# A change to a kernel

A Trainium2 kernel in raw Bass. Each change is traced through the code before it is run; then its result is given, and at the end why.

## The inputs

From the reference program:

~~~python
D_MODEL = 1024
BATCH = 1
SEQ = 512
DEPTH = 2
ATT_HEAD_DIM = 64
ATT_DIM = D_MODEL // 2
ATT_HEADS = ATT_DIM // ATT_HEAD_DIM
Q_BLOCK = 128
CONV_DIM = D_MODEL // 2
CONV_WIDTH = 3
POOL_WINDOWS = (2, 4, 8, 16)
N_POOL_GROUPS = len(POOL_WINDOWS)
POOL_DIM = D_MODEL // 2
POOL_GROUP_DIM = POOL_DIM // N_POOL_GROUPS
N_BRANCHES = 3
BRANCH_DIM = D_MODEL // 2
IN_COLS = 3 * ATT_DIM + 3 * CONV_DIM + POOL_DIM + N_BRANCHES * D_MODEL
PEER_HEADS = 8
N_KEYS = 128
N_EXPERTS = N_KEYS * N_KEYS
PEER_QUERY_DIM = 256
PEER_HALF_DIM = PEER_QUERY_DIM // 2
PEER_TOPK = 16
PEER_TOKEN_CHUNK = 128
PLE_DIM = 256
RMS_EPS = 1e-6
kernel_name = "hybrid_stickbreak_conv_pool_peer"
_drawn_inputs = setup_inputs
def setup_inputs(seed: int = 0) -> dict:
    key = jax.random.key(seed)
    ks = jax.random.split(key, 20)
    def nrm(k, shape, scale):
        return jax.random.normal(k, shape, jnp.float32) * scale
    return {
        "x": nrm(ks[0], (BATCH, SEQ, D_MODEL), 1.0),
        "p": nrm(ks[1], (DEPTH, BATCH, SEQ, PLE_DIM), 1.0),
        "norm_mix": 1.0 + nrm(ks[2], (DEPTH, D_MODEL), 0.02),
        "w_in": nrm(ks[3], (DEPTH, D_MODEL, IN_COLS), D_MODEL ** -0.5),
        "q_norm": 1.0 + nrm(ks[4], (DEPTH, ATT_HEAD_DIM), 0.02),
        "k_norm": 1.0 + nrm(ks[5], (DEPTH, ATT_HEAD_DIM), 0.02),
        "conv_w": nrm(ks[6], (DEPTH, CONV_WIDTH, CONV_DIM), CONV_WIDTH ** -0.5),
        "pool_w": nrm(ks[7], (DEPTH, N_POOL_GROUPS, POOL_GROUP_DIM, POOL_GROUP_DIM), POOL_GROUP_DIM ** -0.5),
        "pool_scale": 1.0 + nrm(ks[8], (DEPTH, POOL_DIM), 0.02),
        "w_branch": nrm(ks[9], (DEPTH, N_BRANCHES, BRANCH_DIM, D_MODEL), BRANCH_DIM ** -0.5),
        "w_out": nrm(ks[10], (DEPTH, D_MODEL, D_MODEL), D_MODEL ** -0.5),
        "norm_ffn": 1.0 + nrm(ks[11], (DEPTH, D_MODEL), 0.02),
        "w_query": nrm(ks[12], (DEPTH, D_MODEL, PEER_HEADS * PEER_QUERY_DIM), D_MODEL ** -0.5),
        "sub_keys": nrm(ks[13], (DEPTH, PEER_HEADS, 2, N_KEYS, PEER_HALF_DIM), PEER_HALF_DIM ** -0.5),
        "expert_u": nrm(ks[14], (DEPTH, N_EXPERTS, D_MODEL), D_MODEL ** -0.5),
        "expert_v": nrm(ks[15], (DEPTH, N_EXPERTS, D_MODEL), PEER_HEADS ** -0.5),
        "norm_ple": 1.0 + nrm(ks[16], (DEPTH, D_MODEL), 0.02),
        "w_ple_gate": nrm(ks[17], (DEPTH, D_MODEL, D_MODEL), D_MODEL ** -0.5),
        "w_ple_proj": nrm(ks[18], (DEPTH, PLE_DIM, D_MODEL), PLE_DIM ** -0.5),
    }
def setup_inputs(seed=0):
    import zlib
    import numpy as np
    out = dict(_drawn_inputs(seed))
    spreads = {}
    factors = {'q_norm': 4.365, 'k_norm': 4.07, 'pool_scale': 2.696, 'norm_ple': 32.829}
    for name, (base, spread) in spreads.items():
        noise = np.random.default_rng([zlib.crc32(name.encode()), seed]).standard_normal(out[name].shape)
        drawn = base * np.exp(spread * noise) if base else spread * noise
        out[name] = __import__('jax').numpy.asarray(drawn.astype(out[name].dtype))
    for name, factor in factors.items():
        out[name] = (out[name] * factor).astype(out[name].dtype)
    return out
~~~

## The kernel

This version passes the check below. Parts that the changes do not touch are left out, as marked.

~~~python
import concourse.bass as bass
from concourse import mybir
from contextlib import ExitStack, contextmanager
P = 128
D, SEQ, DEPTH = 1024, 512, 2
DC = D // P
DH, SCALE_ROOT = 64, 8.0
NBLK = SEQ // P
PAIRS = 4
GROUPS = 4
NB = 3
HP, NK, TOPK = 16, 128, 16
# ... lines 13 to 15 left out
RING, RAW, AHEAD = 8, 4, 4
EG = 4
NG = NK // EG
MT = 3
M = MT * P
# ... lines 21 to 61 left out
NTB = M // TB
QUADS = M // 4
HOT_END = HOT_E + QUADS * 2 // 3
HOT_PARTS = ((HOT_E, (EARLY * EG - HOT_E) // 8), (EARLY * EG, (HOT_END - EARLY * EG) // 8))
assert TB // 4 == DC and HOT_END < EXP_TAIL < LAST_T and (POOL_E - AHEAD) % 8 == 0
def quads_at(e):
# ... lines 68 to 74 stand in the diff
        self.eng, self.sem, self.base, self.k, self.passed = eng, sem, 0, 0, passed
    def link(self, ins, apart=False):
        self.k += 1
        ins.then_inc(self.sem, 1)
        self.eng.wait_ge(self.sem, self.base + self.k)
        if apart:
            self.eng.sem_inc(self.passed, 1)
# ... lines 82 to 89 left out
def trunk_kernel(nc, xT, stream, keys, vec, out):
# ... lines 91 to 100 left out
    def sb(name, off, shape, dt=f32):
        return nc.alloc_sbuf_tensor_at(name, shape, dt, offset=off)
    KB = 1024
    o_h, o_c, o_raw, o_ring, o_x = area(16 * KB), area(4 * KB), area(16 * KB), area(64 * KB), area(32 * KB)
    o_r, o_t, o_b = area(32 * KB), area(19 * KB), area(24 * KB)
# ... lines 106 to 114 left out
    iota = sb("iota", o_c + 2560, [P, NK])
# ... lines 116 to 135 left out
    attSl, attSh = packed("attSl", o_r + 5 * KB, f32r), packed("attSh", o_r + 10 * KB, f32r)
    qb = sb("qb", o_r + 24 * KB, [P, SEQ])
    kb = sb("kb", o_r + 26 * KB, [P, SEQ])
    vb = sb("vb", o_r + 28 * KB, [P, NBLK, P])
    vT = sb("vT", o_r + 30 * KB, [P, SEQ])
    qrs = sb("qrs", o_r + 15 * KB, [P, SEQ])
    ksq = sb("ksq", o_r + 17 * KB, [P, SEQ])
    ccb = sb("ccb", o_r + 19 * KB, [P, SEQ])
    uc = sb("uc", o_t, [P, 2 + SEQ])
    pw = sb("pw", o_t + 2112, [P, 5, 16 + SEQ])
    pfirst = sb("pfirst", o_t + 2112 + 10560, [P, 16])
    pv = sb("pv", o_r + 15 * KB, [P, SEQ])
    ph = sb("ph", o_r + 30 * KB, [P, SEQ], f32r)
    pl = sb("pl", o_r + 17 * KB, [P, SEQ], f32r)
    BR = sb("BR", o_b, [P, NB, GROUPS, SEQ])
# ... lines 151 to 163 stand in the diff
    eqi = sb("eqi", o_r + 8 * KB, [P, PH, TOPK, TOPK])
    cand2 = sb("cand2", o_r, [P, PH, TOPK * TOPK])
    o_s = o_r + 16 * KB
    hv = sb("hv", o_s, [P, HP, TOPK])
    hx = sb("hx", o_s + KB, [P, HP, TOPK], u32)
    hxf = sb("hxf", o_s + 2 * KB, [P, HP, TOPK])
    tv = sb("tv", o_s + 3 * KB, [P, PH, TOPK])
    tx = sb("tx", o_s + 3 * KB + 512, [P, PH, TOPK], u32)
    txa = sb("txa", o_s + 4 * KB, [P, 2, PH, TOPK], u32)
    txf = sb("txf", o_s + 5 * KB, [P, 2, PH, TOPK])
# ... lines 174 to 181 stand in the diff
    cell = [sb(f"cell{i}", o_r + 512 * i, [P, PH, TOPK]) for i in range(4)]
    celli = [sb(f"celli{i}", o_r + 2 * KB + 512 * i, [P, PH, TOPK], u32) for i in range(2)]
    tail_h = sb("tail_h", o_t + 36 * KB + 512, [P, SLOTS], u32)
    tail_v = sb("tail_v", o_t + 37 * KB, [P, SLOTS], u32)
    tail_g = sb("tail_g", o_t + 37 * KB + 512, [P, SLOTS])
    ah = sb("ah", o_r, [P, 2, EG, M], f32r)
    al = sb("al", o_r + 12 * KB, [P, 2, EG, M], f32r)
    af = sb("af", o_r + 24 * KB, [P, EG, M])
    gb = sb("gb", o_t, [P, 2, NTB, EG * TB])
    eb = sb("eb", o_t + 12 * KB, [P, 2, EG, M])
# ... lines 192 to 194 left out
    aval = sb("aval", o_x + 24 * KB + 512, [P, 2, 4])
    vout = sb("vout", o_r, [P, MT, D])
    ge = sb("ge", o_t + 16 * KB, [P, 2, SEQ])
# ... lines 198 to 204 stand in the diff
        x_in, vec_in, keys_in, out_done = [sem("x_in0"), sem("x_in1")], sem("vec_in"), sem("keys_in"), sem("out_done")
        raw_in = [sem(f"raw_in{i}") for i in range(RAW)]
        hi_split = sem("hi_split")
# ... lines 208 to 225 left out
        z_ready, abs_ready, ln_ready, sp_ready = sem("z_ready"), sem("abs_ready"), sem("ln_ready"), sem("sp_ready")
        sp_masked, arg_ready, w_ready, w_masked = sem("sp_masked"), sem("arg_ready"), sem("w_ready"), sem("w_masked")
        sp_hi, sp_lo, signs_ready = sem("sp_hi"), sem("sp_lo"), sem("signs_ready")
# ... lines 229 to 237 stand in the diff
        gate_in = [sem("gate_in0"), sem("gate_in1")]
        early_in, early_out = [sem("early_in0"), sem("early_in1")], [sem("early_out0"), sem("early_out1")]
        a_ready, ah_ready, al_ready = sem("a_ready"), sem("ah_ready"), sem("al_ready")
        exp_ready, dve_step, pool_step = sem("exp_ready"), sem("dve_step"), sem("pool_step")
        block = ctx.enter_context(nc.Block())
        def apart(eng):
            eng.sem_inc(passed, 1)
# ... lines 245 to 275 left out
        def _(pool):
# ... lines 277 to 294 left out
            def gather_squares(o):
                pool.wait_ge(sq_ready, o * DC + 2)
                pool.tensor_tensor(sqs[:, :], sq[:, 0, :], sq[:, 1, :], ALU.add).then_inc(sq_used, 2)
                for c in range(2, DC - 1):
                    pool.wait_ge(sq_ready, o * DC + c + 1)
                    pool.wait_ge(sq_used, 2 + o * DC + c)
                    pool.tensor_tensor(sqs[:, :], sqs[:, :], sq[:, c % 2, :], ALU.add).then_inc(sq_used, 1)
            gather_squares(0)
            with pool.Fori(0, DEPTH) as l:
# ... lines 304 to 314 left out
                def split(k, i=0):
                    n = l * T + i * 8 + k
                    pool.wait_ge(hi_split, n + 1)
                    pool.tensor_tensor(lo[k % RING][:, :], raw[k % RAW][:, :], hi[k % RING][:, :].bitcast(f32),
                                       ALU.subtract).then_inc(lo_split, 1)
# ... lines 320 to 324 left out
                def cells(q):
# ... lines 326 to 336 left out
                for u in range(2):
                    pool.wait_ge(early_out[u], 16 + (l + 1) * (NK * 8))
# ... lines 339 to 347 left out
        def _(act):
# ... lines 349 to 355 left out
            def split(l, k, i=0):
# ... lines 357 to 360 left out
                act.activation(hi[k % RING][:, 0:w], raw[k % RAW][:, 0:w], ACT.Copy).then_inc(hi_split, 1)
# ... lines 362 to 370 left out
            def round_h(l, k, c):
                gain = vt[:, bass.ds(l * (3 * DC) + C_GAIN + k * DC + c, 1)]
                act.activation(xh[:, c, :], hT[:, c, :], ACT.Copy, scale=gain).then_inc(xh_ready, 1)
# ... lines 374 to 386 left out
            act.activation(tri_r[:, :], negtri[:, :], ACT.Copy).then_inc(signs_ready, 1)
            act.activation(ones_r[:, :], negones[:, :], ACT.Copy).then_inc(signs_ready, 1)
            with act.Fori(0, DEPTH) as l:
                root(l, 0)
                with act.Fori(0, PAIRS) as b:
# ... lines 392 to 406 left out
                    for h in range(2):
# ... lines 408 to 416 left out
                        for i, s in enumerate(reversed(range(NBLK))):
                            act.wait_ge(sp_masked, a + i + 1)
                            act.activation(attSh[s][:, :], attS[s][:, :], ACT.Copy).then_inc(sp_hi, 1)
                        split(l, 7 if h == 0 else 9, b)
                        if h:
                            act.wait_ge(pooled, l * PAIRS + b + 1)
                            act.activation(ph[:, :], pv[:, :], ACT.Copy).then_inc(pooled_hi, 1)
# ... lines 424 to 437 left out
                for j in range(NB):
# ... lines 439 to 442 left out
                    for c in range(GROUPS):
                        if j == 0:
                            act.wait_ge(x_read, l * X_READ + (NB - 1) * (DC - 1) + c + 1)
                        act.activation(brh[:, j % 2, c, :], BR[:, j, c, :], ACT.Copy).then_inc(br_hi, 1)
# ... lines 447 to 449 left out
                for m in range(DC):
# ... lines 451 to 453 left out
                    act.activation(mh[:, m, :], G3[:, 0, m, :], ACT.Copy).then_inc(mix_hi, 1)
# ... lines 455 to 457 left out
                    round_h(l, 1, m)
                    square(l, 1, m)
                act.wait_ge(tile_done, RING + l * T + N_QRY)
# ... lines 461 to 472 stand in the diff
                        act.wait_ge(x_read, l * X_READ + NB * (DC - 1) + c + 1)
                    act.activation(xh[:, c, :], xn[c][:, :], ACT.Copy).then_inc(xh_ready, 1)
                for k in range(HP):
                    if k == HP - 1:
# ... lines 477 to 479 left out
                    act.activation(qh[:, k % 2, :], bank[k % 2][:, :], ACT.Copy).then_inc(qh_ready, 1)
                    if k == HP - 1:
# ... lines 482 to 488 left out
                act.wait_ge(keys_lo, l + 1)
                apart(act)
                def dense_gelu(k, row, i=0):
                    e = k - N_U
                    act.wait_ge(tile_done, RING + l * T + i * 8 + k + 1)
                    act.wait_ge(early_out[k % 2], l * (NK * 8) + i * 64 + (16 + e // 2 * 16))
# ... lines 495 to 506 left out
                for e in range(HOT_E):
                    dense_gelu(N_U + e, even(e))
                    for c, (_, after) in enumerate(TURNS):
# ... lines 510 to 525 stand in the diff
                        t, q = n // DC, n % DC
                        if q == DC - 1:
                            act.wait_ge(hot_added, 2 + l * QUADS + (n + 1))
                            act.dma_start(gate_table[t:t + 1, :, :].rearrange("a p n -> (a p) n"),
                                          stage[t % 2][:, :, :].rearrange("p k t -> p (k t)")).then_inc(table_out[t % 2], 16)
# ... lines 531 to 534 left out
                def fetch(g, r, u):
# ... lines 536 to 538 left out
                    act.dma_start(eb[:, u, :, :], early[:, bass.ds(g * EG, EG), 0:M]).then_inc(early_in[u], 16)
                def high(g, u):
                    act.wait_ge(a_ready, l * NG + g + 1)
                    act.activation(ah[:, u, :, :], af[:, :, :], ACT.Copy).then_inc(ah_ready, 1)
# ... lines 543 to 552 left out
                for u in range(2):
                    act.wait_ge(early_out[u], 16 + (l + 1) * (NK * 8))
# ... lines 555 to 573 left out
                for m in range(MT):
                    act.activation(vout[:, m, 0:SEQ], bank[m * 2][:, :], ACT.Copy).then_inc(vout_left, 1)
                def take_pj(m):
# ... lines 577 to 580 left out
                    act.activation(pj[:, m, :], bank[6 + m % 2][:, :], ACT.Copy).then_inc(pj_out, 1)
# ... lines 582 to 627 left out
        def _(dve):
# ... lines 629 to 636 left out
            dve.sem_inc(hot_added, 2)
            dve.sem_inc(ple_scaled, 2)
            def split(l, k, i=0):
# ... lines 640 to 642 left out
                dve.tensor_tensor(lo[k % RING][:, 0:w], raw[k % RAW][:, 0:w],
                                  hi[k % RING][:, 0:w].bitcast(f32), ALU.subtract).then_inc(lo_split, 1)
            def inverse(l, k):
                dve.wait_ge(root_ready, l * 3 + k + 1)
                ins = dve.reciprocal(rs[k][:, :], rs[k][:, :])
                link(ins)
            def low_h(l, k, c, n):
                gain = vt[:, bass.ds(l * (3 * DC) + C_GAIN + k * DC + c, 1)]
                dve.wait_ge(xh_ready, n + c + 1)
                dve.scalar_tensor_tensor(xl[:, c, :], hT[:, c, :], gain, xh[:, c, :].bitcast(f32),
                                         ALU.mult, ALU.subtract).then_inc(xl_ready, 1)
# ... lines 654 to 662 left out
            with steps.loop(DEPTH, DVE_LAYER) as l:
# ... lines 664 to 667 left out
                with steps.loop(PAIRS, DVE_PAIR) as b:
# ... lines 669 to 673 left out
                    dve.tensor_tensor(qb[:, :], bank[0][:, :], rs[0][:, :], ALU.mult).then_inc(dve_evac, 1)
                    split(l, 4, b)
                    dve.wait_ge(tile_done, n0 + 2)
                    dve.tensor_tensor(kb[:, :], bank[1][:, :], rs[0][:, :], ALU.mult).then_inc(dve_evac, 1)
                    dve.wait_ge(qk_root, s1 * 2 + 1)
                    link(dve.reciprocal(qrs[:, :], qrs[:, :]))
                    dve.scalar_tensor_tensor(qb[:, :], qb[:, :], vt[:, bass.ds(l + C_QG, 1)], qrs[:, :],
                                             ALU.mult, ALU.mult).then_inc(qk_ready, 1)
                    split(l, 5, b)
                    dve.wait_ge(tile_done, n0 + 3)
                    dve.tensor_tensor(vT[:, :], bank[4][:, :], rs[0][:, :], ALU.mult).then_inc(dve_evac, 1)
                    dve.wait_ge(qk_root, s1 * 2 + 2)
                    link(dve.reciprocal(ksq[:, :], ksq[:, :]))
                    dve.scalar_tensor_tensor(kb[:, :], kb[:, :], vt[:, bass.ds(l + C_KG, 1)], ksq[:, :],
                                             ALU.mult, ALU.mult).then_inc(qk_ready, 1)
                    def softplus(h, meanwhile):
# ... lines 690 to 696 left out
                        for i, s in enumerate(reversed(range(NBLK))):
                            dve.wait_ge(ln_ready, a + i + 1)
                            dve.scalar_tensor_tensor(attS[s][:, :], bank[4 + s][:, s * P:SEQ], 0.0,
                                                     attE[s][:, :], ALU.max, ALU.add).then_inc(sp_ready, 1)
                        for i, s in enumerate(reversed(range(NBLK))):
                            dve.wait_ge(sp_hi, a + i + 1)
                            dve.tensor_tensor(attSl[s][:, :], attS[s][:, :],
                                              attSh[s][:, :].bitcast(f32), ALU.subtract).then_inc(sp_lo, 1)
# ... lines 705 to 708 left out
                    def pool_tokens():
# ... lines 710 to 717 left out
                        dve.tensor_tensor(pv[:, 0:16], pfirst[:, :], pw[:, 0, 16:32], ALU.subtract).then_inc(pooled, 1)
                    softplus(0, turn_v)
                    dve.wait_ge(tile_done, n0 + 4)
                    dve.tensor_tensor(pw[:, 0, 16:], bank[0][:, :], rs[0][:, :], ALU.mult).then_inc(dve_evac, 1)
                    split(l, 7, b)
                    dve.wait_ge(tile_done, n0 + 5)
                    dve.tensor_tensor(ccb[:, :], bank[1][:, :], rs2[:, :], ALU.mult).then_inc(dve_evac, 1)
# ... lines 725 to 729 left out
                    dve.tensor_tensor(pl[:, :], pv[:, :], ph[:, :].bitcast(f32), ALU.subtract).then_inc(pooled_lo, 1)
                    taken(5)
                    dve.wait_ge(tile_done, n0 + 6)
                    dve.tensor_tensor(uc[:, 2:2 + SEQ], bank[0][:, :], ccb[:, :], ALU.mult).then_inc(dve_evac, 1)
# ... lines 734 to 743 left out
                    dve.tensor_tensor(y, bank[1][:, :], y, ALU.mult).then_inc(dve_evac, 1)
# ... lines 745 to 748 left out
                    dve.tensor_scalar(BR[:, 2, bass.ds(b, 1), :].rearrange("p a t -> p (a t)"), bank[2][:, :],
                                      vt[:, bass.ds(l * GROUPS + b + C_PS, 1)], None, ALU.mult).then_inc(dve_evac, 1)
                    split(l, 11, b)
                with dve.Fori(0, NB) as j:
                    for m in range(DC):
                        dve.wait_ge(tile_done, RING + l * T + N_GATE + j * 8 + m + 1)
                        dve.tensor_tensor(G3[:, bass.ds(j, 1), m, :].rearrange("p a t -> p (a t)"), bank[4 + m % 2][:, :],
                                          rs[0][:, :], ALU.mult).then_inc(gate_scaled, 1)
# ... lines 757 to 763 left out
                def mixed_low(m):
                    dve.wait_ge(mix_hi, l * DC + m + 1)
                    dve.tensor_tensor(ml[:, m, :], G3[:, 0, m, :], mh[:, m, :].bitcast(f32), ALU.subtract).then_inc(mix_lo, 1)
                branch_low(0)
                for j in range(NB):
                    for m in range(DC):
# ... lines 770 to 774 left out
                        dve.tensor_tensor(G3[:, j, m, :], G3[:, j, m, :], bank[m % 2][:, :], ALU.mult).then_inc(dve_evac, 1)
# ... lines 776 to 781 left out
                        if j:
                            dve.wait_ge(dve_evac, 4 + l * V_ALL + V_BR + j * DC + m + 1)
                            add = dve.tensor_tensor(G3[:, 0, m, :], G3[:, 0, m, :], G3[:, j, m, :], ALU.add)
                            if j == 1:
                                link(add)
                            else:
                                add.then_inc(mix_ready, 1)
# ... lines 789 to 791 left out
                for m in range(DC):
                    dve.wait_ge(tile_done, RING + l * T + N_OUT + m + 1)
                    dve.tensor_tensor(hT[:, m, :], hT[:, m, :], bank[m % 2][:, :], ALU.add).then_inc(dve_evac, 1)
                    if m < DC - 1:
                        split(l, N_OUT + m + AHEAD)
# ... lines 797 to 806 stand in the diff
                            low_xn(c)
                    dve.wait_ge(qh_ready, l * HP + k + 1)
                    dve.tensor_tensor(ql[:, k % 2, :], bank[k % 2][:, :], qh[:, k % 2, :].bitcast(f32), ALU.subtract)\
                       .then_inc(dve_evac, 1)
                    if k == HP - 1:
# ... lines 812 to 816 left out
                    if 3 <= k < 3 + DC:
                        c = k - 3
                        dve.scalar_tensor_tensor(xn[c][:, :], hT[:, c, :], vt[:, bass.ds(l * (3 * DC) + C_GAIN + DC + c, 1)],
                                                 rs[1][:, :], ALU.mult, ALU.mult).then_inc(xn_ready, 1)
# ... lines 821 to 830 stand in the diff
                            last = op(j)
                        link(last, True)
                    def sc(j):
                        return SC[:, c, j, :]
                    batch(HP, lambda j: dve.max(hv[:, j, 0:8], sc(j)))
                    batch(HP, lambda j: dve.max_index(hx[:, j, 0:8], hv[:, j, 0:8], sc(j)))
                    batch(HP, lambda j: dve.match_replace(S2[:, j, :], hv[:, j, 0:8], sc(j), LOWEST))
                    batch(HP, lambda j: dve.max(hv[:, j, 8:16], S2[:, j, :]))
                    batch(HP, lambda j: dve.max_index(hx[:, j, 8:16], hv[:, j, 8:16], S2[:, j, :]))
# ... lines 840 to 842 left out
                    link(dve.tensor_tensor(cand[:, :, :, :], half[0].unsqueeze(3).to_broadcast(full),
                                           half[1].unsqueeze(2).to_broadcast(full), ALU.add), True)
# ... lines 845 to 858 left out
                    for z, eq in ((0, eqi), (1, eqj)):
                        link(dve.tensor_tensor(eq[:, :, :, :], txf[:, z, :, :].unsqueeze(3).to_broadcast(full),
                                               iota[:, 0:TOPK].unsqueeze(1).unsqueeze(1).to_broadcast(full), ALU.is_equal))
                        link(dve.tensor_tensor(eq[:, :, :, :], eq[:, :, :, :],
                                               hxf[:, z::2, :].unsqueeze(2).to_broadcast(full), ALU.mult))
                        link(dve.tensor_reduce(slot3[:, z, :, :], eq[:, :, :, :], AX.X, ALU.add))
                    dve.wait_ge(ex_ready, l * NBLK + c + 1)
                    link(dve.tensor_reduce(ssum[:, 0, :], ex[:, :, :], AX.X, ALU.add))
                    link(dve.reciprocal(ssum[:, 1, :], ssum[:, 0, :]))
                    gates = dve.tensor_tensor(slot3[:, 2, :, :], ex[:, :, :],
                                              ssum[:, 1, :].unsqueeze(2).to_broadcast([P, PH, TOPK]), ALU.mult)
                    if c < MT:
                        gates.then_inc(slots_ready, 1)
                    else:
                        link(gates)
                dve.wait_ge(sc_ready, (l + 1) * HP)
                apart(dve)
# ... lines 876 to 908 stand in the diff
                apart(dve)
                select(MT)
                i1, i2 = slot3[:, 0, :, :], slot3[:, 1, :, :]
# ... lines 912 to 916 left out
                link(dve.tensor_scalar(cell[1][:, :, :], i1, float(4 * (LAST_E + 1)), float(EG), ALU.is_ge, ALU.mult))
                link(dve.scalar_tensor_tensor(cell[2][:, :, :], cell[0][:, :, :], float(EG), cell[1][:, :, :],
                                              ALU.mult, ALU.add))
                link(dve.scalar_tensor_tensor(cell[3][:, :, :], i1, tile0[:, 0:1], cell[2][:, :, :], ALU.add, ALU.add))
                link(dve.tensor_scalar(tile0[:, :], tile0[:, :], float(T), None, ALU.add))
                link(dve.scalar_tensor_tensor(flat(tail_v[:, :]), cell[3][:, :, :], float(P), i2, ALU.mult, ALU.add))
# ... lines 923 to 926 left out
                def gated(g, u, turn):
                    dve.wait_ge(gate_in[u], l * (NG * 8) + turn * 16)
                    dve.wait_ge(early_in[u], l * (NG * 8) + turn * 16)
                    dve.tensor_tensor(af[:, :, :].rearrange("p k (b t) -> p k b t", t=TB),
                                      eb[:, u, :, :].rearrange("p k (b t) -> p k b t", t=TB),
                                      gb[:, u, :, :].rearrange("p b (k t) -> p k b t", t=TB), ALU.mult).then_inc(a_ready, 1)
# ... lines 933 to 936 left out
                def period(i, z, prep=True):
# ... lines 938 to 944 left out
                    for r in range(4):
                        dve.wait_ge(vrow_in[r], l * (SLOTS * 4) + i * 32 + (z * 16 + 16))
                        dve.wait_ge(axpy_done, l * SLOTS + i * 8 + (z * 4 + r + 1))
                        dve.scalar_tensor_tensor(acc[:, :], vrow[r][:, :], aval[:, z, r:r + 1], acc[:, :],
                                                 ALU.mult, ALU.add).then_inc(axpy_done, 1)
# ... lines 950 to 971 left out
                def add_values(c):
                    dve.wait_ge(turned_back, l * DC + c + 1)
                    dve.tensor_tensor(hT[:, c, :], hT[:, c, :], bank[2 * c % 6 + c // 3 % 2][:, :], ALU.add).then_inc(dve_evac, 1)
# ... lines 975 to 996 left out
                for m in range(DC):
# ... lines 998 to 1002 left out
                    dve.tensor_tensor(ge[:, m % 2, :], bank[4 + m % 2][:, :], rs[2][:, :], ALU.mult).then_inc(ple_scaled, 1)
                    dve.wait_ge(act_evac, 2 + l * A_ALL + A_PLE + m + 1)
                    link(dve.tensor_tensor(pj[:, m, :], pj[:, m, :], ge[:, m % 2, :], ALU.mult))
                    dve.tensor_tensor(hT[:, m, :], hT[:, m, :], pj[:, m, :], ALU.add).then_inc(ple_added, 1)
# ... lines 1007 to 1011 left out
        def _(pe):
# ... lines 1013 to 1016 left out
            def three(out_ap, w, mov_h, mov_l, first, last):
                slot, a = w
                for i, (st, mv) in enumerate(((hi, mov_h), (hi, mov_l), (lo, mov_h))):
                    ins = pe.matmul(out_ap, st[slot][:, a:a + P], mv, start=first and i == 0, stop=last and i == 2)
                return ins
            def dense(l, k, out_ap, mov, i=0, after=None, half=None, late=None, signal=False):
                if half != 1:
                    pe.wait_ge(lo_split, RAW + l * T + i * 8 + k + 1)
                for c in range(DC) if half is None else range(half * DC // 2, (half + 1) * DC // 2):
# ... lines 1026 to 1029 left out
                    ins = three(out_ap, (k % RING, c * P), mov[0][:, c, :], mov[1][:, c, :], c == 0, c == DC - 1)
                    if signal and c < DC - 1:
                        ins.then_inc(x_read, 1)
                if half != 0:
                    ins.then_inc(tile_done, 1)
            def last_sums(o):
# ... lines 1036 to 1038 left out
                pe.matmul(bank[6][:, :], ones[:, :], sq[:, 1, :], start=False, stop=True,
                          skip_group_check=True).then_inc(sq_used, 1)
            with pe.Fori(0, DEPTH) as l:
                def pair(b, first):
# ... lines 1043 to 1053 left out
                    def scores(h):
                        r = h * DH
                        for s in reversed(range(NBLK)):
                            pe.matmul(bank[4 + s][:, s * P:SEQ], kb[r:r + DH, s * P:(s + 1) * P], qb[r:r + DH, s * P:SEQ],
                                      start=True, stop=True, skip_group_check=True).then_inc(z_ready, 1)
                    def remain(h):
                        a = s1 * 8 + h * 4
                        for i, s in enumerate(reversed(range(NBLK))):
                            pe.wait_ge(sp_lo, a + i + 1)
                            for j in range(s, NBLK):
                                for part in (attSh, attSl):
                                    ins = pe.matmul(bank[4 + s][:, j * P:SEQ], (tri_r if j == s else ones_r)[:, :],
                                                    part[j][:, :], start=False, stop=True, skip_group_check=True)
                            ins.then_inc(arg_ready, 1)
                    def weigh(h):
                        r = h * DH
                        pe.wait_ge(w_masked, s1 * 8 + h * 4 + 4)
                        for s in range(NBLK):
                            ins = pe.matmul(bank[3][r:r + DH, s * P:SEQ], vb[:, s, r:r + DH], attW[s][:, :],
# ... lines 1073 to 1088 left out
                    for s in range(NBLK):
                        ins = pe.transpose(bank[2][:, s * P:(s + 1) * P], vT[:, s * P:(s + 1) * P], ident[:, :])
                    ins.then_inc(v_turned, 1)
# ... lines 1092 to 1114 left out
                for j in range(NB):
                    for m in range(DC):
# ... lines 1117 to 1120 left out
                        for c in range(GROUPS):
                            if m == 0:
                                pe.wait_ge(br_lo, (l * NB + j) * GROUPS + c + 1)
                            ins = three(bank[m % 2][:, :], (k % RING, (m % 2 * GROUPS + c) * P), brh[:, j % 2, c, :],
                                        brl[:, j % 2, c, :], c == 0, c == GROUPS - 1)
                        ins.then_inc(tile_done if m % 2 else half_out, 1)
# ... lines 1127 to 1129 left out
                def key_scores(k):
                    n = k
                    pe.wait_ge(dve_evac, 4 + l * V_ALL + V_QRY + n + 1)
                    if k >= 2:
# ... lines 1134 to 1145 stand in the diff
                    dense(l, N_QRY + k, bank[k % 2][:, :], (xh, xl), 0, (xl_ready, l * (4 * DC) + DC) if k == 0 else None,
                          late=l * 3 + 1 if k == 0 else None, signal=k == HP - 1)
                    if k:
                        key_scores(k - 1)
                    if k == 8:
                        pe.wait_ge(rs_ready, l + 1)
                        for c in range(NBLK):
                            ins = pe.transpose(bank[7][:, c * P:(c + 1) * P], rs[1][:, c * P:(c + 1) * P], ident[:, :])
                        ins.then_inc(rs_turned, 1)
                key_scores(HP - 1)
# ... lines 1156 to 1158 left out
                        dense(l, N_U + k, bank[4 + k % 2][:, :], (xh, xl), i, (xl_ready, l * (4 * DC) + 2 * DC) if k == 0 else None)
                def turn_slots(c):
                    pe.wait_ge(slots_ready, l * MT + c + 1)
                    for z in range(3):
# ... lines 1163 to 1168 stand in the diff
                    turn_slots(c)
                    e += n
                experts(e, HOT_E - e)
                for at, turns in HOT_PARTS:
                    with pe.Fori(0, turns) as i:
                        for k in range(8):
# ... lines 1175 to 1178 left out
                            for c in range(DC):
                                if c % 4 == 0 and c // 4 < len(quads):
                                    n = quads[c // 4]
                                    pe.wait_ge(hot_ready, l * QUADS + i * 12 + n + 1)
# ... lines 1183 to 1189 stand in the diff
                                            c == 0, c == DC - 1)
                            ins.then_inc(tile_done, 1)
                with pe.Fori(0, (LAST_T - HOT_END) // 8) as i:
                    experts(HOT_END, 8, i)
                experts(LAST_T, NK - LAST_T)
                def values(i, z, first=False, last=False):
                    pe.wait_ge(al_ready, l * NG + i * 2 + z + 1)
                    for k in range(EG):
                        s = N_V + z * EG + k
                        pe.wait_ge(lo_split, RAW + l * T + i * 8 + s + 1)
                        for m in range(MT):
                            for n, (a, w) in enumerate(((ah, hi), (ah, lo), (al, hi))):
                                for h in range(2):
                                    ins = pe.matmul(bank[m * 2 + h][:, :], a[:, z, k, m * P:(m + 1) * P],
# ... lines 1204 to 1206 left out
                        ins.then_inc(tile_done, 1)
                pe.wait_ge(act_evac, 2 + l * A_ALL + A_U + NK)
# ... lines 1209 to 1216 left out
                def project(m):
                    if m >= 2:
                        pe.wait_ge(pj_out, l * DC + m - 1)
                    for c in range(2):
                        pt, w = (N_PT + c) % RING, (N_PT + 2 + c) % RING
                        ins = three(bank[6 + m % 2][:, :], (w, m * P), hi[pt][:, 0:SEQ], lo[pt][:, 0:SEQ], c == 0, c == 1)
                    if m < DC - 1:
                        ins.then_inc(v_out, 1)
                    else:
                        ins.then_inc(tile_done, 4)
                def turn_values(c):
                    if c == 3:
                        pe.wait_ge(vout_right, (l + 1) * MT)
                    if c >= 6:
                        pe.wait_ge(dve_evac, 4 + l * V_ALL + V_ADD + c - 5)
                    for m in range(MT + 1):
                        rows = vout[:, m, c * P:(c + 1) * P] if m < MT else acc[:, c * P:(c + 1) * P]
                        ins = pe.transpose(bank[2 * c % 6 + c // 3 % 2][:, m * P:(m + 1) * P], rows, ident[:, :])
                    ins.then_inc(turned_back, 1)
                project(0)
                project(1)
                pe.wait_ge(vout_left, (l + 1) * MT)
# ... lines 1239 to 1281 left out
def kernel(**inputs):
# ... lines 1283 to 1302 left out
    ins = {"xT": xT, "stream": stream, "keys": keys, "vec": vec}
# ... lines 1304 to 1310 left out
~~~

## The check

Each version is built for the chip and then run in the instruction-level simulator with its race detector on. The run must end, and the outputs must be finite and agree with the reference within bounds. A version can fail by a data race, a semaphore race, a deadlock, NaN or inf, wrong values, a read of memory that it has not written, or a refusal by the build. The simulator fills memory that was never written with NaN and refuses most reads of bytes that still belong to an earlier tile.

## Change 1, to the kernel above

~~~diff
--- before.py
+++ after.py
@@ -68,7 +68,7 @@
     k = (e - HOT_E) % 8
     first = (e - HOT_E) // 8 * 12 + k // 2 * 3 + k % 2 * 2
     return range(first, first + 2 - k % 2)
-DVE_LAYER, DVE_PAIR, DVE_TURN = 396, 12, 2
+DVE_LAYER, DVE_PAIR, DVE_TURN = 206, 12, 2
 LOWEST = -3.0e38
 class Steps:
     def __init__(self, eng, sem, passed):
@@ -151,13 +151,12 @@
     G3 = sb("G3", o_r, [P, NB, DC, SEQ])
     mh = sb("mh", o_r + 16 * KB, [P, DC, SEQ], f32r)
     ml = sb("ml", o_r + 32 * KB, [P, DC, SEQ], f32r)
-    keyh = sb("keyh", o_r, [P, HP, NK], f32r)
-    keyl = sb("keyl", o_r + 8 * KB, [P, HP, NK], f32r)
+    keyhl = sb("keyhl", o_r, [P, HP, 2, NK], f32r)
     qh = sb("qh", o_r + 16 * KB, [P, 2, SEQ], f32r)
     ql = sb("ql", o_r + 20 * KB, [P, 2, SEQ], f32r)
     keyraw = sb("keyraw", o_r + 24 * KB, [P, HP, NK])
     SC = sb("SC", o_t, [P, NBLK, HP, NK])
-    tabs = sb("tabs", o_t + 32 * KB, [P, 3, M])
+    tabs = sb("tabs", o_t + 32 * KB, [P, 4, M])
     S2 = sb("S2", o_r, [P, HP, NK])
     eqj = sb("eqj", o_r, [P, PH, TOPK, TOPK])
     cand = sb("cand", o_r + 8 * KB, [P, PH, TOPK, TOPK])
@@ -174,8 +173,8 @@
     ex = sb("ex", o_s + 6 * KB, [P, PH, TOPK])
     ssum = sb("ssum", o_t + 38 * KB, [P, 2, PH])
     slot3 = sb("slot3", o_s + 6 * KB + 512, [P, 3, PH, TOPK])
-    LB = sb("LB", o_r + 16 * KB, [P, 2, 4, 2, NK], f32r)
-    RB = sb("RB", o_r + 24 * KB, [P, 2, 4, NK], f32r)
+    found = sb("found", o_r + 16 * KB, [P, 2, 2, 4, NK], f32r)
+    LB = sb("LB", o_r + 24 * KB, [P, 2, 4, 2, NK], f32r)
     gates_h = sb("gates_h", o_t + 36 * KB + 512, [P, M], f32r)
     eo = sb("eo", o_t + 39 * KB, [P, 2, SEQ])
     stage = [sb("stage0", o_t, [P, NK, TB]), sb("stage1", o_r, [P, NK, TB])]
@@ -198,7 +197,9 @@
     pj = sb("pj", o_t + 20 * KB, [P, DC, SEQ])
     ctx = ExitStack()
     with ctx:
-        bank = [ctx.enter_context(nc.psum_tensor(f"bank{i}", [P, SEQ], f32)) for i in range(8)]
+        banks = ctx.enter_context(nc.psum_tensor("banks", [P, 8, SEQ], f32))
+        bank = [banks[:, i, :] for i in range(8)]
+        hot_pair = [banks[:, b:b + 2, :].rearrange("p z (t h k) -> p h k (z t)", h=2, k=NK) for b in (6, 0)]
         hot_bank = [bank[6:8], bank[0:2]]
         def sem(name):
             return ctx.enter_context(nc.semaphore(name))
@@ -229,9 +230,11 @@
         pv_ready, pv_taken = sem("pv_ready"), sem("pv_taken")
         pooled, pooled_hi, pooled_lo = sem("pooled"), sem("pooled_hi"), sem("pooled_lo")
         br_hi, br_lo, mix_ready, mix_hi, mix_lo = sem("br_hi"), sem("br_lo"), sem("mix_ready"), sem("mix_hi"), sem("mix_lo")
+        sc_high = sem("sc_high")
         keys_hi, keys_lo, qh_ready, scores_out, sc_ready = sem("keys_hi"), sem("keys_lo"), sem("qh_ready"), sem("scores_out"), sem("sc_ready")
         top_ready, ex_ready, slots_ready, turned, tabs_ready = sem("top_ready"), sem("ex_ready"), sem("slots_ready"), sem("turned"), sem("tabs_ready")
-        hot_ready, hot_added, gates_hi = sem("hot_ready"), sem("hot_added"), sem("gates_hi")
+        found_ready = sem("found_ready")
+        hot_ready, hot_added, gates_low = sem("hot_ready"), sem("hot_added"), sem("gates_low")
         hot_used = sem("hot_used")
         staged = sem("staged")
         table_out = [sem("table_out0"), sem("table_out1")]
@@ -461,12 +464,13 @@
                 act.dma_start(keyraw[:, :, :], keys[bass.ds(l, 1), :, :, :].rearrange("a p h k -> (a p) h k"))\
                    .then_inc(keys_in, 16)
                 act.wait_ge(keys_in, l * 16 + 16)
-                act.activation(keyh[:, :, :], keyraw[:, :, :], ACT.Copy).then_inc(keys_hi, 1)
+                act.activation(keyhl[:, :, 0, :], keyraw[:, :, :], ACT.Copy).then_inc(keys_hi, 1)
                 def take_scores(l, k):
                     act.wait_ge(scores_out, l * HP + k + 1)
-                    act.activation(SC[:, :, k, :],
-                                   bank[2 + k % 2][:, :].rearrange("p (c k) -> p c k", k=NK), ACT.Copy)\
-                       .then_inc(sc_ready, 1)
+                    for z in range(2):
+                        part = bank[4 - k % 2 * 2 + z][:, :].rearrange("p (c h k) -> p c h k", h=2, k=NK)
+                        out = act.activation(SC[:, z * 2:z * 2 + 2, k, :], part[:, :, 0, :], ACT.Copy)
+                    out.then_inc(sc_high, 1)
                 def round_xn(c):
                     act.wait_ge(xn_ready, l * DC + c + 1)
                     if c < DC - 1:
@@ -510,16 +514,14 @@
                         if e == after:
                             exponents(c)
                 act.wait_ge(tabs_ready, (l + 1) * MT)
-                act.activation(gates_h[:, :], tabs[:, 2, :], ACT.Copy).then_inc(gates_hi, 1)
+                apart(act)
                 for e in range(HOT_E, HOT_END):
                     for n in quads_at(e):
                         t, q = n // DC, n % DC
                         if q == 0:
                             act.wait_ge(table_out[t % 2], l * (NTB * 8) + (t // 2 * 16 + 16))
                         act.wait_ge(hot_used, 2 + l * QUADS + (n + 1))
-                        for z in range(2):
-                            out = act.activation(stage[t % 2][:, :, q * 4 + z * 2:q * 4 + z * 2 + 2],
-                                                 hot_bank[n % 2][z][:, :].rearrange("p (t h k) -> p h k t", h=2, k=NK)[:, 0], ACT.Copy)
+                        out = act.activation(stage[t % 2][:, :, q * 4:q * 4 + 4], hot_pair[n % 2][:, 1], ACT.Copy)
                         out.then_inc(staged, 1)
                     dense_gelu(N_U + e, even(e) if e < EARLY * EG else odd(e))
                     for n in quads_at(e):
@@ -797,10 +799,16 @@
                     low_h(l, 1, m, l * (4 * DC) + DC)
                 split(l, N_OUT + DC - 1 + AHEAD)
                 dve.wait_ge(keys_hi, l + 1)
-                dve.tensor_tensor(keyl[:, :, :], keyraw[:, :, :], keyh[:, :, :].bitcast(f32), ALU.subtract).then_inc(keys_lo, 1)
+                dve.tensor_tensor(keyhl[:, :, 1, :], keyraw[:, :, :], keyhl[:, :, 0, :].bitcast(f32), ALU.subtract).then_inc(keys_lo, 1)
                 def low_xn(c):
                     dve.wait_ge(xh_ready, l * (4 * DC) + 2 * DC + c + 1)
                     dve.tensor_tensor(xl[:, c, :], xn[c][:, :], xh[:, c, :].bitcast(f32), ALU.subtract).then_inc(xl_ready, 1)
+                def take_scores(k):
+                    dve.wait_ge(sc_high, l * HP + k + 1)
+                    for z in range(2):
+                        part = bank[4 - k % 2 * 2 + z][:, :].rearrange("p (c h k) -> p c h k", h=2, k=NK)
+                        out = dve.tensor_tensor(SC[:, z * 2:z * 2 + 2, k, :], SC[:, z * 2:z * 2 + 2, k, :], part[:, :, 1, :], ALU.add)
+                    out.then_inc(sc_ready, 1)
                 for k in range(HP):
                     if k == HP - 1:
                         for c in range(DC - 1):
@@ -821,10 +829,17 @@
                     if k == 12:
                         dve.wait_ge(rs_turned, l + 1)
                         link(dve.tensor_copy(rsT[:, :], bank[7][:, 0::P]))
+                    if k:
+                        take_scores(k - 1)
+                take_scores(HP - 1)
                 def take_tabs(c):
                     dve.wait_ge(turned, l * MT + c + 1)
-                    dve.tensor_copy(tabs[:, :, c * P:(c + 1) * P],
-                                    bank[6][:, 0:3 * P].rearrange("p (z t) -> p z t", z=3)).then_inc(tabs_ready, 1)
+                    cut = slice(c * P, (c + 1) * P)
+                    link(dve.tensor_copy(gates_h[:, cut], bank[6][:, 2 * P:3 * P]))
+                    dve.tensor_tensor(tabs[:, 2, cut], bank[6][:, 2 * P:3 * P], gates_h[:, cut].bitcast(f32), ALU.subtract)\
+                       .then_inc(gates_low, 1)
+                    dve.tensor_copy(tabs[:, 0:2, cut],
+                                    bank[6][:, 0:2 * P].rearrange("p (z t) -> p z t", z=2)).then_inc(tabs_ready, 1)
                 def select(c):
                     def batch(n, op):
                         for j in range(n):
@@ -876,33 +891,27 @@
                 for c in range(MT):
                     select(c)
                 take_tabs(MT - 1)
-                dve.wait_ge(gates_hi, l + 1)
-                link(dve.tensor_tensor(tabs[:, 2, :], tabs[:, 2, :], gates_h[:, :].bitcast(f32), ALU.subtract))
+                dve.wait_ge(gates_low, (l + 1) * MT)
                 def one_hots(n):
-                    u, four = n % 2, [P, 4, NK]
-                    def column(table):
-                        return table[:, n * 4:n * 4 + 4].unsqueeze(2).to_broadcast(four)
-                    def tokens():
-                        return iota[:, :].unsqueeze(1).to_broadcast(four)
-                    found = LB[:, u, :, 0, :].bitcast(f32)
+                    u, cut = n % 2, slice(n * 4, n * 4 + 4)
                     dve.wait_ge(hot_used, l * QUADS + (n + 1))
-                    eq = dve.tensor_tensor(LB[:, u, :, 0, :], tokens(), column(tabs[:, 0, :]), ALU.is_equal)
-                    link(eq)
-                    dve.tensor_tensor(RB[:, u, :, :], tokens(), column(tabs[:, 1, :]), ALU.is_equal)
-                    link(dve.tensor_tensor(LB[:, u, :, 1, :], found, column(tabs[:, 2, :]), ALU.mult))
-                    dve.tensor_tensor(LB[:, u, :, 0, :], found, column(gates_h[:, :].bitcast(f32)), ALU.mult).then_inc(hot_ready, 1)
+                    two = [P, 2, 4, NK]
+                    dve.tensor_tensor(found[:, u, :, :, :], iota[:, :].unsqueeze(1).unsqueeze(1).to_broadcast(two),
+                                      tabs[:, 0:2, cut].unsqueeze(3).to_broadcast(two), ALU.is_equal).then_inc(found_ready, 1)
+                    if n >= 2:
+                        add_low(n - 2)
+                    dve.wait_ge(found_ready, l * QUADS + (n + 1))
+                    four = [P, 4, 2, NK]
+                    dve.tensor_tensor(LB[:, u, :, :, :], found[:, u, 0, :, :].bitcast(f32).unsqueeze(2).to_broadcast(four),
+                                      tabs[:, 2:4, cut].rearrange("p h t -> p t h").unsqueeze(3).to_broadcast(four), ALU.mult)\
+                       .then_inc(hot_ready, 1)
                 def add_low(n):
                     t, q = n // DC, n % DC
                     dve.wait_ge(staged, l * QUADS + (n + 1))
-                    for z in range(2):
-                        cells = stage[t % 2][:, :, q * 4 + z * 2:q * 4 + z * 2 + 2]
-                        add = dve.tensor_tensor(cells, cells,
-                                                hot_bank[n % 2][z][:, :].rearrange("p (t h k) -> p h k t", h=2, k=NK)[:, 1], ALU.add)
-                    add.then_inc(hot_added, 1)
+                    cells = stage[t % 2][:, :, q * 4:q * 4 + 4]
+                    dve.tensor_tensor(cells, cells, hot_pair[n % 2][:, 0], ALU.add).then_inc(hot_added, 1)
                 for n in range(QUADS):
                     one_hots(n)
-                    if n >= 2:
-                        add_low(n - 2)
                 add_low(QUADS - 2)
                 add_low(QUADS - 1)
                 dve.wait_ge(table_out[1], 16 + (l + 1) * (NTB * 8))
@@ -1134,12 +1143,11 @@
                         pe.wait_ge(sc_ready, l * HP + n - 1)
                     pe.wait_ge(keys_lo, l + 1)
                     for c in range(NBLK):
-                        o = bank[2 + k % 2][:, c * P:(c + 1) * P]
-                        kh, kl = keyh[:, n, :], keyl[:, n, :]
+                        o = bank[4 - k % 2 * 2 + c // 2][:, c % 2 * 2 * NK:(c % 2 + 1) * 2 * NK]
                         a, b_ = (t[:, k % 2, c * P:(c + 1) * P] for t in (qh, ql))
-                        pe.matmul(o, a, kh, start=True, stop=False)
-                        pe.matmul(o, a, kl, start=False, stop=False)
-                        ins = pe.matmul(o, b_, kh, start=False, stop=True)
+                        pe.matmul(o, a, keyhl[:, n, :, :].rearrange("p h k -> p (h k)"), start=True, stop=False,
+                                  skip_group_check=True)
+                        ins = pe.matmul(o[:, 0:NK], b_, keyhl[:, n, 0, :], start=False, stop=True, skip_group_check=True)
                     ins.then_inc(scores_out, 1)
                 for k in range(HP):
                     pe.wait_ge(dve_evac, 4 + l * V_ALL + V_QRY + k - 1)
@@ -1163,6 +1171,7 @@
                         ins = pe.transpose(bank[6][:, z * P:(z + 1) * P], slot3[:, z, :, :].rearrange("p h k -> p (h k)"),
                                            ident[:, :])
                     ins.then_inc(turned, 1)
+                pe.wait_ge(sc_ready, (l + 1) * HP - 1)
                 e = 0
                 for c, (n, _) in enumerate(TURNS):
                     experts(e, n)
@@ -1183,7 +1192,7 @@
                                     pe.wait_ge(hot_added, l * QUADS + i * 12 + n + 1)
                                     for q in range(4):
                                         ins = pe.matmul(hot_bank[n % 2][q // 2][:, q % 2 * 2 * NK:(q % 2 + 1) * 2 * NK],
-                                                        RB[:, n % 2, q, :], LB[:, n % 2, q, :, :].rearrange("p h k -> p (h k)"),
+                                                        found[:, n % 2, 1, q, :], LB[:, n % 2, q, :, :].rearrange("p h k -> p (h k)"),
                                                         start=True, stop=True, skip_group_check=True)
                                     ins.then_inc(hot_used, 1)
                                 ins = three(bank[4 + k % 2][:, :], ((N_U + e) % RING, c * P), xh[:, c, :], xl[:, c, :],
~~~

### Trace

1. Hunks, in order.
- `DVE_LAYER` 396 to 206: base step of `dve_step` per layer.
- `keyh`, `keyl` merge into `keyhl` (o_r, 16 KB, f32r); `tabs` gains a fourth row.
- `found` (o_r+16 KB, 8 KB) and `LB` (o_r+24 KB, 8 KB) replace `LB`, `RB`.
- One PSUM tensor `banks`; views `bank`, `hot_pair`.
- New semaphores `sc_high`, `found_ready`, `gates_low`; `gates_hi` goes.
- ACT: key high half into `keyhl[:, :, 0, :]`; `take_scores` reads banks 4,5 or 2,3 and raises `sc_high`.
- ACT: the `gates_h` copy becomes `apart(act)`; staging is one copy from `hot_pair[n % 2][:, 1]`.
- DVE: key low half; new `take_scores` adds the second half and raises `sc_ready`.
- DVE: `take_tabs` writes `gates_h` and `tabs[:, 2]`.
- DVE: `one_hots` and `add_low` rewritten without links.
- PE: `key_scores` uses two matmuls per block; new wait on `sc_ready`; `found` replaces `RB`.

2. Does 206 match the links? Removed: the link after `gates_hi` (1) and two links per `one_hots`. M = 384, QUADS = 96, so 192. Added: one link per `take_tabs`, one call per `turned` increment, MT = 3. 396 - 1 - 192 + 3 = 206. The constant agrees. Only `take_tabs(MT - 1)` is printed; the calls for c = 0, 1 are in left-out lines.

3. Does `tabs` with four rows collide with a neighbour? It starts at o_t+32768 and holds 4 x 384 x 4 = 6144 bytes, ending at o_t+38912 = o_t+38 KB, exactly where `ssum` starts. Row 3 starts at 32768 + 3 x 1536 = 37376. `gates_h` sits at 36 KB + 512 = 37376 with 1536 bytes. So `tabs[:, 3, :]` is `gates_h` byte for byte, on purpose: row 2 is the low part, row 3 the high part.

4. Who writes row 3 before `tabs[:, 2:4, cut]` reads it? Under the name `tabs`, nobody: `take_tabs` writes `tabs[:, 2, cut]` and `tabs[:, 0:2, cut]`. The bytes of row 3 are written by `dve.tensor_copy(gates_h[:, cut], bank[6][:, 2 * P:3 * P])`, for cuts 0:128, 128:256, 256:384, each linked. The bytes are written and ordered, but through another tensor. The simulator refuses most reads of bytes that still belong to an earlier tile. Does that strike here? The printed kernel holds no case that settles it: the `bitcast` reads keep the same tensor, and every other overlay shown (`cand2`, `eqj`, `S2`) is written under its own name first as far as printed. Here the last writer is `gates_h` and the reader is `tabs`, at n = 0 with columns 0:4, on every schedule. `tabs` never owned those bytes, so the read meets bytes belonging to a different tensor. This is a live fault of kind G, first reached in layer 0 at `one_hots(0)`.

5. Score layout. For k = 0: base bank 4; c = 0 writes bank 4 columns 0:256, c = 1 columns 256:512, c = 2, 3 bank 5. For k = 1 and k = 15: banks 2, 3; k = 8: banks 4, 5. The moving operand `keyhl[:, n, :, :]` is 256 contiguous columns: qh x kh lands in h = 0, qh x kl in h = 1, and ql x kh adds onto `o[:, 0:NK]`. The Trainium skill, PSUM — Partial Sum Buffer, states that a first matmul clears the written-bits of the whole bank but not the data, and warns about two groups open together. Here c = 0 has issued both matmuls before c = 1 starts, and matmuls complete in order, so no group is open. The view `(c h k)` gives c = 2, h = 2, k = 128, matching `SC[:, z * 2:z * 2 + 2, k, :]`. The three terms are all summed.

6. Bank sharing and waits for scores. ACT waits `scores_out >= k + 1`, and PE's next block goes to the other bank pair. DVE waits `sc_high >= k + 1`, raised on ACT's second copy, so ACT and DVE do not read one bank together. PE reuse: `pe.wait_ge(sc_ready, l * HP + n - 1)`; for n = 2 that is 1, raised by DVE `take_scores(0)`, the last reader of banks 4, 5. Cycle? DVE at k = 1 writes `ql`, then waits `sc_high >= 1`; PE `key_scores(0)` needs only `ql` of k = 0, already counted. At k = 2, `key_scores(1)` follows `dense` k = 2, which waits `dve_evac` for k = 0. No cycle appears. ACT's call sites of `take_scores` are left out.

7. Banks 4, 5 before and after. Earlier users are the gate matmuls, read by `gate_scaled` on DVE long before the `dve_evac` value that `key_scores(0)` waits on. Afterwards `experts` writes `bank[4 + k % 2]`. The last score block there is k = 14; `pe.wait_ge(sc_ready, (l + 1) * HP - 1)` is 15, raised by `take_scores(14)`. That line closes it.

8. `keyhl` spans o_r to o_r+16 KB, the bytes of the two old tensors. The DVE read of half 0 follows `keys_hi`; PE waits `keys_lo`. Both halves are written as `keyhl`.

9. `take_tabs`. After `turned`, three DVE reads of bank 6, each with one PSUM input. The subtract reads `gates_h` after the link. `gates_low` reaches 3 per layer, and `dve.wait_ge(gates_low, (l + 1) * MT)` covers row 2. Rows 0:2 of the last cut come from the copy that raises `tabs_ready`; DVE's own wait on it is not printed. `one_hots(0)` reads columns 0:4, written two calls earlier; columns 256 onward are first read at n = 64, many waits later. At most a possible race report, later than step 4.

10. `one_hots` counts. `hot_used` starts at 2 (ACT waits `2 + ... + (n + 1)`). n = 0 waits 1, passes; n = 2 waits 3, so PE quad 0 has finished with `found[:, 0]` and `LB[:, 0]`; n = 95 waits 96, quad 93. `found_ready >= n + 1` orders the product after the compare. `add_low(0)` now precedes `hot_ready` for n = 2: it needs `staged >= 1`, which needs PE quad 0, which needs `hot_ready >= 1`. PE quad 2 waits `hot_added >= 3`, given by `add_low(0)`. The chain advances.

11. Halves. `tabs[:, 2:4]` as `p t h` puts low at h = 0, high at h = 1. ACT copies h = 1, DVE adds h = 0. In `hot_pair`, z steps 512, t steps 256 with count 2, so `(z t)` merges to step 256, count 4; token index z x 2 + t equals q, matching `q // 2` and `q % 2` on PE. One ACT or DVE read now spans two banks of one tensor; `staged` and `hot_added` still separate the engines. `found` over `hv`..`slot3` is written after `turned` for the last c, as bytes o_r+16 KB to +24 KB.

12. Weighing. Link count, banks, semaphores and values close. The one fault that every schedule reaches is step 4: the product in `one_hots(0)` reads `tabs[:, 3]`, bytes last written as `gates_h` and never as `tabs`. A build refusal of the two-bank view or the four-dimensional broadcasts would come earlier but is shown by no printed line. If ownership were tracked by byte only, the link in `take_tabs` would make the read sound and the version would pass. The forecast is a refused read of another tensor's bytes.

Verdict before the run: it reads memory that it has not written, or goes out of bounds (chance of passing: 40 in 100).

### Result

The version read memory that it had not written, or went out of bounds.

~~~text
RuntimeError: Attempt to read data for sbuf tensor tabs_142 (id: 99) accessed memory that's potentially conflicting with
  - gates_h_160 (line 102, 
~~~

## Trying a fix

Step 4 found this: `tabs_142` is the reader, `tabs[:, 2:4, cut]`, and `gates_h_160` owns row 3's 1536 bytes. Line 102 is the allocation in `sb`; the message is cut after it. Making `gates_h` a view of `tabs[:, 3, :]` gives writer and reader one tensor.

~~~diff
--- before.py
+++ after.py
@@ -176,5 +176,5 @@
     found = sb("found", o_r + 16 * KB, [P, 2, 2, 4, NK], f32r)
     LB = sb("LB", o_r + 24 * KB, [P, 2, 4, 2, NK], f32r)
-    gates_h = sb("gates_h", o_t + 36 * KB + 512, [P, M], f32r)
+    gates_h = tabs[:, 3, :].bitcast(f32r)
     eo = sb("eo", o_t + 39 * KB, [P, 2, SEQ])
     stage = [sb("stage0", o_t, [P, NK, TB]), sb("stage1", o_r, [P, NK, TB])]
~~~

The linked copy in `take_tabs` now writes row 3 as `tabs`, still with an f32r output, so the product reads bytes its own tensor owns. Address, space and the 206 links stay. The risks are an f32r bitcast used as an output, for which no printed line is a precedent, a left-out use of `gates_h`, and a later race or wrong value in `one_hots` or `add_low` that the early stop hid. Chance of passing: 74 in 100.

The patched version passed the check.

The patched version passed in the simulator (it was not run on a chip). The run confirms that `tabs[:, 3, :].bitcast(f32r)` is accepted as the output of `tensor_copy`, and the simulator found no second fault behind the refused read. The patch changes no address, instruction or wait, so the program does the same as before and only the check is quieted. It gives up the separate allocation of `gates_h` and no part of the change.

## Why change 1 failed

The rule comes from the message and the check: most reads of bytes that belong to one tensor through another are refused. Before the change `tabs` had three rows, ended where `gates_h` began, and `gates_h` was read under its own name.

By the code only the checker objects: the `link` on the copy and `dve.wait_ge(gates_low, (l + 1) * MT)` order both rows' writes before the read (not run on a chip).

The trace in hindsight. Step 4 decided it, on the offsets of step 3, and both hold. The message settles what step 12 left open: ownership does not go by byte alone.

Steps 2 and 9 rested on left-out `take_tabs` calls, step 6 on ACT's left-out call sites, and step 10 inferred the start value 2 of `hot_used` from ACT's wait.

The patched version keeps 206, the two-bank `hot_pair` view, the broadcast shapes and the `tabs_ready` copy of step 9. The build accepts them and the simulator reports no race there, which settles nothing about the chip.

To carry over. When a change widens a tensor placed with `alloc_sbuf_tensor_at` so that one operand covers two adjacent buffers, compute each row's offset and check that every row read was last written through that same tensor, directly or by a view of it; the simulator refuses most such reads even when the write is ordered.
